# A change to a kernel

A Trainium2 kernel in raw Bass for eight cores. Each change is traced through the code before it is run; then its result is given, and at the end why.

## The inputs

From the reference program:

~~~python
D_MODEL = 2048
BATCH = 4
SEQ = 2048
DEPTH = 1
DEC_BATCH = 128
DEC_SEQ = 4
PAST_LEN = 16384
MIX_WIDTH = D_MODEL
C_CONV = MIX_WIDTH // 2
C_POOL = MIX_WIDTH - C_CONV
CONV_HEADS = 8
CONV_HEAD_DIM = C_CONV // CONV_HEADS
CONV_WIDTH = 31
POOL_WINDOWS = (2, 4, 8, 16)
N_POOL_GROUPS = len(POOL_WINDOWS)
POOL_GROUP = C_POOL // N_POOL_GROUPS
MAX_WINDOW = max(POOL_WINDOWS)
D_FF = 4 * D_MODEL
N_META = 16
EPS = 1e-6
def setup_inputs(seed: int = 0) -> dict:
    key = jax.random.key(seed)
    ks = jax.random.split(key, 20)
    f32 = jnp.float32
    n = lambda k, s, sc: jax.random.normal(k, s, f32) * sc
    return {
        "x_prompt": n(ks[0], (BATCH, SEQ, D_MODEL), 1.0),
        "x_sample": n(ks[1], (DEC_BATCH, DEC_SEQ, D_MODEL), 1.0),
        "state_conv": n(ks[2], (DEPTH, DEC_BATCH, CONV_WIDTH - 1, C_CONV), 0.5),
        "state_pool": n(ks[3], (DEPTH, DEC_BATCH, MAX_WINDOW - 1, C_POOL), 1.0),
        "meta_tokens": n(ks[4], (N_META, D_MODEL), 1.0),
        "norm_mix_g": 1.0 + n(ks[5], (DEPTH, D_MODEL), 0.02),
        "w_in": n(ks[6], (DEPTH, D_MODEL, 2 * C_CONV + C_POOL), D_MODEL ** -0.5),
        "w_dw": n(ks[7], (DEPTH, CONV_WIDTH, C_CONV), CONV_WIDTH ** -0.5),
        "b_dw": n(ks[8], (DEPTH, C_CONV), 0.02),
        "conv_ln_g": 1.0 + n(ks[9], (DEPTH, C_CONV), 0.02),
        "conv_ln_b": n(ks[10], (DEPTH, C_CONV), 0.02),
        "w_pool": n(ks[11], (DEPTH, N_POOL_GROUPS, POOL_GROUP, POOL_GROUP), POOL_GROUP ** -0.5),
        "pool_scale": 1.0 + n(ks[12], (DEPTH, C_POOL), 0.1),
        "w_out": n(ks[13], (DEPTH, C_CONV + C_POOL, D_MODEL), (C_CONV + C_POOL) ** -0.5),
        "norm_ffn_g": 1.0 + n(ks[14], (DEPTH, D_MODEL), 0.02),
        "w_up": n(ks[15], (DEPTH, D_MODEL, D_FF), D_MODEL ** -0.5),
        "w_down": n(ks[16], (DEPTH, D_FF, D_MODEL), D_FF ** -0.5),
        "final_norm_g": 1.0 + n(ks[17], (D_MODEL,), 0.02),
    }
~~~

## The kernel

This version passes the check below. Parts that the changes do not touch are left out, as marked.

~~~python
import contextlib
import numpy as np
import concourse.bass as bass
import concourse.mybir as mybir
from concourse.bass_utils import run_bass_kernel_spmd
F32 = mybir.dt.float32
BF16 = mybir.dt.bfloat16
AF = mybir.ActivationFunctionType
ALU = mybir.AluOpType
D = 2048
NPR = 1024
NH = 30
NS = 64
NSEQ = 16
PC = NH + NPR
NCOL = PC + NS
NTOK = NPR + NS
CC = 1024
DFF = 8192
EPS = 1e-6
WINDOWS = (2, 4, 8, 16)
UW = 1608
RW = 1600
XW = PC + NSEQ * 19
NR = 9
ARENA_BYTES = 212800
def bc(ap, dims):
    return bass.AP(ap.tensor, ap.offset, [list(ap.ap[0])] + [list(d) for d in dims])
TB = [(0, 512), (512, 512), (1024, 94)]
TBK = [(0, 512), (512, 512), (1024, 64)]
NG, GF = 4, 16
CA, CB0, CC0 = (448, 640), (0, 320), (320, 128)
PASS_A = [(960, 128), (448, 512)]
ROWS_C = [(0, 4), (4, 4), (8, 4), (12, 3), (15, 1)]
NLATE = 7
def up_blocks(g, f):
    return (1, 2, 0) if (g, f) == (NG - 1, GF - 1) else (0, 1, 2)
FIRST = [("g", 0), ("a", 0), ("g", 1), ("a", 1), ("g", 2)]
MAIN = [("x", 7), ("x", 6), ("cv", 0), ("g", 3), ("ln", 0), ("a", 3), ("cv", 1), ("x", 5), ("ln", 1), ("g", 4),
# ... lines 40 to 42 left out
CHUNKS = FIRST + [("a", 2)] + [it for it in MAIN if it[0] in "gax"]
MIXED = [("a", 2, 0), ("g", 0, 2), ("a", 2, 1), ("a", 0, 2), ("g", 1, 2), ("a", 1, 2), ("g", 2, 2), ("a", 2, 2)]
ROW = {"a": 0, "g": CC, "x": 2 * CC}
GATE_ORDER = [(j, tb) for tb in range(3) for j in range(3)] + [(j, tb) for j in range(3, 8) for tb in range(3)]
def build():
    nc = bass.Bass("TRN2", target_bir_lowering=False)
    dr = lambda n, s, k="ExternalInput": nc.dram_tensor(n, s, F32, kind=k).ap()
    xs0_d = dr("xs0", [8, 128, 1024])
    xs1_d = dr("xs1", [8, 128, 1024])
    xs2_d = dr("xs2", [128, 16 * 94])
    xr_d = dr("xr", [4, 128, 4 * NTOK])
    win_d = dr("w_in", [24, 128, D])
    wout_d = dr("w_out", [16, 128, D])
# ... lines 56 to 61 left out
    i32_d = dr("i32", [128, 32])
    uch_d = dr("uch", [8, 128, NSEQ * 34])
    xph_d = dr("xph", [8, 128, NSEQ * 19])
    sc_d = dr("sc", [NSEQ, 30, CC])
    sp_d = dr("sp", [NSEQ, 15, CC])
    y_d = dr("y", [128, 16, NTOK], "ExternalOutput")
    uo_d = dr("uo", [128, 8 * 94], "ExternalOutput")
    xo_d = dr("xo", [128, 8 * 94], "ExternalOutput")
    nch_d = dr("nch", [NSEQ, 26, CC], "ExternalOutput")
    nph_d = dr("nph", [NSEQ, 11, CC], "ExternalOutput")
    with contextlib.ExitStack() as st:
        arena = st.enter_context(nc.sbuf_tensor("arena", [128, ARENA_BYTES // 4], F32))
        psum = st.enter_context(nc.psum_tensor("psum", [128, 8, 512], F32))
        sem = lambda n: st.enter_context(nc.semaphore(n))
        def view(off, dtype, nelem):
            nb = nelem * (4 if dtype == F32 else 2)
            assert off % 4 == 0 and nb % 4 == 0 and off + nb <= ARENA_BYTES, (off, nb)
            v = arena[:, off // 4:(off + nb) // 4]
            return v if dtype == F32 else v.bitcast(dtype)
        cur = [0]
        def alloc(nbytes):
            o = cur[0]
            cur[0] += (nbytes + 31) // 32 * 32
            return o
# ... lines 86 to 89 left out
        o_xfp = alloc(8 * 94 * 4)
        o_ring = alloc(NR * 4096)
        o_ht = alloc(16 * NCOL * 2)
        o_hc = alloc(16 * NTOK * 2)
        o_p = alloc(32768 + 3 * UW * 2)
        o_z = alloc(8 * NTOK * 4 + 3 * 2048 + NTOK * 4)
        assert cur[0] <= ARENA_BYTES, cur[0]
        o_u = o_p + 32768
        o_c32 = o_z + 4 * RW * 2 + 64
        o_v = o_c32 + 2 * NTOK * 4
        o_cb = o_v + NTOK * 4
        o_wt = o_cb + 2 * NTOK * 2
        o_sig = o_wt + 2 * 2048
        assert o_sig + 2 * NCOL * 4 <= o_z + 8 * NTOK * 4 + 3 * 2048 + NTOK * 4
        onesf = view(o_onesf, F32, 128)
        onesb = view(o_onesb, BF16, 128)
        GV = view(o_gv, F32, 48).rearrange("p (k c) -> p k c", k=3)
        PRM = view(o_prm, F32, 32).rearrange("p (j k) -> p j k", j=8)
        TAP = view(o_tap, F32, 256).rearrange("p (j k) -> p j k", j=8)
        I32 = view(o_i32, F32, 32)
        EPSC = view(o_eps, F32, 1)
        WP = view(o_wp, BF16, 2048).rearrange("p (g k d) -> p g k d", g=4, k=2)
        RSB = view(o_rs, F32, NCOL)
        UFP = view(o_ufp, F32, 752).rearrange("p (j t) -> p j t", j=8)
        XFP = view(o_xfp, F32, 752).rearrange("p (j t) -> p j t", j=8)
        RING = [view(o_ring + s * 4096, BF16, D) for s in range(NR)]
        W16 = [r.rearrange("p (c e) -> p c e", c=16) for r in RING]
        WL = [view(o_ht + i * 4096, BF16, D) for i in range(NLATE)]
        WL16 = [r.rearrange("p (c e) -> p c e", c=16) for r in WL]
        HT = view(o_ht, BF16, 16 * NCOL).rearrange("p (c t) -> p c t", c=16)
        H2T = view(o_ht, BF16, 16 * NTOK).rearrange("p (c t) -> p c t", c=16)
        HC = view(o_hc, BF16, 16 * NTOK).rearrange("p (c t) -> p c t", c=16)
        AT = view(o_hc, BF16, 16 * NTOK).rearrange("p (c t) -> p c t", c=16)
        XS0 = view(o_hc, F32, 16 * 512).rearrange("p (c t) -> p c t", c=16)
        XS1 = view(o_p, F32, 16 * 512).rearrange("p (c t) -> p c t", c=16)
        XS2 = view(o_z, F32, 16 * 94).rearrange("p (c t) -> p c t", c=16)
        SQA = [view(o_z + 6016 + s * 2048, F32, 512) for s in range(4)]
        SQ2 = view(o_z + 6016 + 8192, F32, 16 * 94)
        ACCA = view(o_z + 6016 + 8192 + 6016, F32, NCOL)
        XB = [view(o_p + s * XW * 4, F32, XW) for s in range(2)]
        SAB = [view(o_p + (2 + s) * XW * 4, F32, XW) for s in range(2)]
        PD = [view(o_p + 4 * XW * 4 + s * XW * 2, BF16, XW) for s in range(4)]
        U = [view(o_u + s * UW * 2, BF16, UW) for s in range(3)]
        R = [view(o_z + q * RW * 2, BF16, RW) for q in range(4)]
        C32 = [view(o_c32 + s * NTOK * 4, F32, NTOK) for s in range(2)]
        V = view(o_v, F32, NTOK)
        CB = view(o_cb, BF16, NTOK)
        CSQ = view(o_cb + NTOK * 2, BF16, NTOK)
        WT = [view(o_wt + s * 2048, BF16, 1024).rearrange("p (q k m) -> p q k m", q=4, k=8) for s in range(2)]
        SIG = [view(o_sig + s * NCOL * 4, F32, NCOL) for s in range(2)]
        X1 = [view(o_p + d * NTOK * 4, F32, NTOK) for d in range(8)] + [view(o_z + d * NTOK * 4, F32, NTOK) for d in range(8)]
        X1Q = [view(o_p, F32, 4 * NTOK), view(o_p + 16 * NTOK, F32, 4 * NTOK), view(o_z, F32, 4 * NTOK), view(o_z + 16 * NTOK, F32, 4 * NTOK)]
        RR = [view(o_z + 8 * NTOK * 4 + s * 2048, F32, 512) for s in range(3)]
        SQL = [view(o_z + 8 * NTOK * 4 + s * 2560, F32, 640) for s in range(2)]
        ACC = view(o_z + 8 * NTOK * 4 + 3 * 2048, F32, NTOK)
        ACC4 = ACC[:, 512:1024]
        def bank(b, n=512):
            return psum[:, b, 0:n]
        units, RANK = {}, {}
        reader_of, count = [], {"act": 0, "dve": 0}
        def unit(name, engine):
            units[name] = len(reader_of)
            count[engine] += 1
            reader_of.append((engine, count[engine]))
            RANK[name] = count[engine]
        for kind, j in FIRST[:2]:
            unit((kind, j, 0), "dve")
        unit(("ss", 0, 0), "act")
        for kind, j in FIRST[2:]:
            unit((kind, j, 0), "dve")
        for kind, j in FIRST:
# ... lines 161 to 165 left out
        for kind, j in MAIN:
            for tb in range(3):
                if kind in "gax":
                    unit((kind, j, tb), "dve")
                if kind == "cv":
                    unit((kind, j, tb), "act")
                if kind == "ln":
# ... lines 173 to 177 left out
        WO_ORDER = [(d, tb) for d in range(14) for tb in range(3)] + [(d, tb) for tb in range(3) for d in (14, 15)]
        for d, tb in WO_ORDER:
            unit(("wo", d, tb), "dve")
        for g in range(NG):
            for f in range(GF):
                for tb in up_blocks(g, f):
                    if g == 0 and f == 0:
                        unit(("ss", 1, tb), "act")
                    unit(("up", g, f, tb), "dve")
# ... lines 187 to 201 left out
        unit(("ss", 2, 3), "act")
        def done(name):
            return units[name] + 1
        LAST = [done((kind, j, 2)) for kind, j in CHUNKS]
        LAST += [done(("wo", d, 2)) for d in range(16)]
        for g in range(NG):
            LAST += [done(("up", g, f, up_blocks(g, f)[2])) for f in range(GF)]
            if g < NG - 1:
                LAST += [done(("dn", g, d, 2)) for d in range(16)]
        BLK_WO, BLK_UP = 24, 40
        GI = {jt: n + 1 for n, jt in enumerate(GATE_ORDER)}
        RSI = {}
        for k in range(3):
            for tb in range(3):
                RSI[(k, tb)] = 3 * k + tb + 1
        RSI[(2, 1)], RSI[(2, 2)], RSI[(2, 0)], RSI[(2, 3)] = 7, 8, 9, 10
        s_unit = sem("unit_done")
        s_read = {"act": sem("act_read_bank"), "dve": sem("dve_read_bank")}
        s_w = [sem("w_in%d" % i) for i in range(NR)]
        s_wl = [sem("w_late_in%d" % i) for i in range(NLATE)]
        s_x0 = [sem("x0_in%d" % i) for i in range(8)]
        s_x1 = [sem("x1_in%d" % i) for i in range(8)]
        s_x2 = sem("x2_in")
        s_gv, s_par, s_wp = sem("gv_in"), sem("par_in"), sem("wp_in")
        s_hist = [sem("hist_in%d" % i) for i in range(3)]
        s_xh = [sem("xhist_in%d" % i) for i in range(2)]
        s_xr = [sem("xr_in%d" % i) for i in range(7)]
        s_r = sem("r_in")
        s_const = sem("const_ready")
        s_sq, s_acc = sem("square"), sem("sum_step")
        s_hta, s_htd = sem("ht_act"), sem("ht_dve")
        s_ln0, s_rs = sem("ln_of_ss"), sem("rs_ready")
        s_sig, s_sgr = sem("sigmoid"), sem("sig_rs")
        s_u, s_xb, s_pstep, s_pool = sem("u_done"), sem("xb_done"), sem("pool_step"), sem("pool_done")
        s_wt, s_cb, s_m2 = sem("wt_ready"), sem("cb_ready"), sem("mu_sq")
        s_lv, s_rstd, s_z, s_sg, s_ct = sem("ln_v"), sem("rstd"), sem("z_ready"), sem("silu_gate"), sem("ct_ready")
        s_h2, s_at = sem("h2_ready"), sem("at_done")
        s_y, s_out, s_copy = sem("y_ready"), sem("y_out"), sem("hist_out")
        s_yg = sem("y_times_g")
        def sync_program():
            eng = nc.sync
            eng.dma_start(out=GV, in_=gv_d.rearrange("p (k c) -> p k c", k=3)).then_inc(s_gv, 16)
            for i in range(8):
# ... lines 245 to 247 left out
            for i in range(8):
                eng.dma_start(out=XS1[:, 2 * i:2 * i + 2, :], in_=xs1_d[i].rearrange("p (c t) -> p c t", c=2)).then_inc(s_x1[i], 16)
            eng.dma_start(out=PRM, in_=prm_d.rearrange("p (j k) -> p j k", j=8)).then_inc(s_par, 16)
            eng.dma_start(out=TAP, in_=tap_d.rearrange("p (j k) -> p j k", j=8)).then_inc(s_par, 16)
            eng.dma_start(out=I32, in_=i32_d).then_inc(s_par, 16)
            def load_xhist(k):
                if k == 0:
                    eng.wait_ge(s_acc, 34)
                    eng.wait_ge(s_hta, 16)
                if k >= 2:
                    eng.wait_ge(s_pool, k - 1)
                eng.dma_start(out=XB[k % 2][:, PC:XW], in_=xph_d[7 - k]).then_inc(s_xh[k % 2], 16)
            def load_r(j):
                eng.wait_ge(s_read["dve"], max(RANK[("a", j, tb)] for tb in range(3)))
                eng.wait_ge(s_u, j + 1)
                if j >= 1:
                    eng.wait_ge(s_unit, done(("cv", j - 1, 2)))
                for q in range(4):
                    eng.dma_start(out=R[q], in_=bc(U[j % 3][32 * q:32 * q + 32, :], [[2, 4], [1, RW]])).then_inc(s_r, 16)
            load_xhist(0)
            load_xhist(1)
            load_r(0)
            for kind, j in MAIN:
                if kind == "cv" and j < 7:
                    load_r(j + 1)
                if kind == "x" and 7 - j + 1 >= 2 and j > 0:
                    load_xhist(7 - j + 1)
            eng.wait_ge(s_pool, 8)
            for d in range(4):
                eng.dma_start(out=X1[d], in_=xr_d[0, :, NTOK * d:NTOK * d + NTOK]).then_inc(s_xr[d], 16)
            eng.wait_ge(s_unit, done(("pm", 0, 1, 2)))
            eng.wait_ge(s_r, 64 * 8)
            eng.dma_start(out=X1Q[1], in_=xr_d[1]).then_inc(s_xr[4], 16)
            eng.wait_ge(s_ct, 8)
            eng.dma_start(out=X1Q[2], in_=xr_d[2]).then_inc(s_xr[5], 16)
            eng.dma_start(out=X1Q[3], in_=xr_d[3]).then_inc(s_xr[6], 16)
            eng.wait_ge(s_unit, done(("wo", 15, 2)))
            eng.dma_start(out=uo_d, in_=UFP.rearrange("p j t -> p (j t)")).then_inc(s_out, 16)
            eng.dma_start(out=xo_d, in_=XFP.rearrange("p j t -> p (j t)")).then_inc(s_out, 16)
            eng.dma_start(out=nch_d, in_=sc_d[:, 4:30, :]).then_inc(s_copy, 16)
            eng.dma_start(out=nph_d, in_=sp_d[:, 4:15, :]).then_inc(s_copy, 16)
            n_out = 2
            for k, (c0, n) in enumerate((CA, CB0)):
                for d in range(0, 16, 2):
                    eng.wait_ge(s_y, 16 * k + d + 2)
                    src = X1Q[d // 4].rearrange("p (d t) -> p d t", d=4)[:, d % 4:d % 4 + 2, c0:c0 + n]
                    eng.dma_start(out=y_d[:, d:d + 2, c0:c0 + n], in_=src).then_inc(s_out, 16)
# ... lines 295 to 303 left out
        def gpsimd_program():
            eng = nc.gpsimd
            def load_w(b):
                if b < BLK_WO:
                    kind, j = CHUNKS[b]
                    src = win_d[b]
                elif b < BLK_UP:
                    src = wout_d[b - BLK_WO]
                else:
                    g, i = divmod(b - BLK_UP, 32)
                    src = wup_d[16 * g + i] if i < 16 else wdn_d[16 * g + i - 16]
                if b >= NR:
                    eng.wait_ge(s_unit, LAST[b - NR])
                eng.dma_start(out=RING[b % NR], in_=src).then_inc(s_w[b % NR], 16)
            def load_hist(j):
                if j >= 3:
                    eng.wait_ge(s_r, 64 * (j - 2))
                eng.dma_start(out=U[j % 3][:, PC:PC + NSEQ * 34], in_=uch_d[j]).then_inc(s_hist[j % 3], 16)
            def sig_times_rs(j, tb):
                c0, n = TB[tb]
                eng.wait_ge(s_sig, GI[(j, tb)])
                eng.tensor_tensor(out=SIG[j % 2][:, c0:c0 + n], in0=SIG[j % 2][:, c0:c0 + n], in1=RSB[:, c0:c0 + n], op=ALU.mult
                                  ).then_inc(s_sgr, 1)
            load_w(0)
            eng.memset(onesf, 1.0).then_inc(s_const, 1)
            eng.memset(onesb, 1.0 / 128.0).then_inc(s_const, 1)
            eng.memset(EPSC, EPS).then_inc(s_const, 1)
            for s in range(3):
                eng.memset(U[s][:, PC + NSEQ * 34:UW], 0.0).then_inc(s_const, 1)
            eng.wait_ge(s_x0[4], 16)
            load_w(1)
            eng.wait_ge(s_x0[7], 16)
            for b in range(2, 5):
                load_w(b)
            for j, tb in GATE_ORDER[:2]:
                sig_times_rs(j, tb)
            eng.wait_ge(s_x1[4], 16)
            load_w(5)
            eng.wait_ge(s_x1[7], 16)
            load_w(6)
            for j in range(3):
                load_hist(j)
            load_w(7)
            load_w(8)
            eng.dma_start(out=WP, in_=wpool_d.rearrange("p (g k d) -> p g k d", g=4, k=2)).then_inc(s_wp, 16)
            for j, tb in GATE_ORDER[2:9]:
                sig_times_rs(j, tb)
            eng.wait_ge(s_r, 64)
            for n in range(6):
                load_w(NR + n)
            n = 6
            for kind, j in MAIN:
                if kind == "g":
                    for tb in range(3):
                        sig_times_rs(j, tb)
                if kind in "gax":
                    load_w(NR + n)
                    n += 1
                if kind == "cv" and j + 3 < 8:
                    load_hist(j + 3)
            for b in range(NR + n, 168 - NLATE):
                load_w(b)
            eng.wait_ge(s_unit, done(("up", NG - 1, GF - 1, 0)))
            for i in range(NLATE):
                eng.dma_start(out=WL[i], in_=wdn_d[64 - NLATE + i]).then_inc(s_wl[i], 16)
        def tensor_program():
            eng = nc.tensor
            def begin(name):
                n = units[name]
                if n >= 8:
                    engine, rank = reader_of[n - 8]
                    eng.wait_ge(s_read[engine], rank)
                return n % 8
            def weights(b):
                eng.wait_ge(s_w[b % NR], 16 * (b // NR + 1))
                return b % NR
            def proj(name, slot, tb):
                c0, n = TB[tb]
                b = begin(name)
                for c in range(16):
                    ins = eng.matmul(bank(b, n), W16[slot][:, c, :], HT[:, c, c0:c0 + n], start=(c == 0), stop=(c == 15))
                ins.then_inc(s_unit, 1)
            def sum_squares(k, tb, src, steps):
                c0, n = (TBK if k else TB)[tb]
                b = begin(("ss", k, tb))
                eng.wait_ge(s_acc, steps)
                eng.matmul(bank(b, n), onesf, src[:, c0:c0 + n], start=True, stop=True).then_inc(s_unit, 1)
            eng.wait_ge(s_const, 6)
            slot = weights(0)
            b = begin((FIRST[0][0], FIRST[0][1], 0))
            for c in range(16):
                if c % 2 == 0:
                    eng.wait_ge(s_hta, c // 2 + 1)
                else:
                    eng.wait_ge(s_htd, c // 2 + 1)
                ins = eng.matmul(bank(b), W16[slot][:, c, :], HT[:, c, 0:512], start=(c == 0), stop=(c == 15))
            ins.then_inc(s_unit, 1)
            for n in range(1, 5):
                kind, j = FIRST[n]
# ... lines 403 to 405 left out
            for c in range(16):
                if c % 2 == 0:
                    eng.wait_ge(s_hta, 8 + c // 2 + 1)
                else:
                    eng.wait_ge(s_htd, 9 + c // 2 + 1)
                for n in range(5):
                    kind, j = FIRST[n]
                    b = begin((kind, j, 1)) if c == 0 else units[(kind, j, 1)] % 8
                    ins = eng.matmul(bank(b), W16[n][:, c, :], HT[:, c, 512:1024], start=(c == 0), stop=(c == 15))
                    if c == 15:
                        ins.then_inc(s_unit, 1)
            sum_squares(0, 1, ACCA, 34)
            sum_squares(0, 2, ACCA, 34)
            slot = weights(5)
            for name in MIXED:
                proj(name, CHUNKS.index(name[:2]), name[2])
            def conv(j):
                eng.wait_ge(s_wt, j + 1)
                eng.wait_ge(s_r, 64 * (j + 1))
                for tb, (c0, n) in enumerate(TBK):
                    b = begin(("cv", j, tb))
                    for k in range(8):
                        o = c0 + 8 * (k // 2) + k % 2
                        for q in range(4):
                            dst = psum[32 * q:32 * q + 32, b, 0:n]
                            if tb < 2:
                                rhs = R[q][:, o:o + n]
                            else:
                                dst = dst.rearrange("p (s t) -> p s t", s=NSEQ)
                                rhs = bc(R[q][:, PC - 1024 + o:], [[34, NSEQ], [1, 4]])
                            ins = eng.matmul(dst, WT[j % 2][:, q, k, :], rhs, start=(k == 0), stop=(k == 7))
                    ins.then_inc(s_unit, 1)
            def layer_norm(j):
                eng.wait_ge(s_cb, 6 * j + 6)
                for tb, (c0, n) in enumerate(TBK):
                    b = begin(("mu", j, tb))
                    eng.matmul(bank(b, n), onesb, CB[:, c0:c0 + n], start=True, stop=True).then_inc(s_unit, 1)
                    b = begin(("e2", j, tb))
                    eng.matmul(bank(b, n), onesb, CSQ[:, c0:c0 + n], start=True, stop=True).then_inc(s_unit, 1)
            def pool_mm(gi):
                eng.wait_ge(s_wp, 16)
                eng.wait_ge(s_pool, 8 - 2 * gi)
                for tb, (c0, n) in enumerate(TBK):
                    for oc in range(2):
                        b = begin(("pm", gi, oc, tb))
                        for kc in range(2):
                            src = PD[(7 - 2 * gi - kc) % 4]
                            if tb < 2:
                                out, rhs = bank(b, n), src[:, NH + c0:NH + c0 + n]
                            else:
                                out = bank(b, n).rearrange("p (s t) -> p s t", s=NSEQ)
                                rhs = bc(src[:, PC + 15:], [[19, NSEQ], [1, 4]])
                            ins = eng.matmul(out, WP[:, gi, kc, oc * 128:(oc + 1) * 128], rhs, start=(kc == 0), stop=(kc == 1))
                        ins.then_inc(s_unit, 1)
            def out_part(d, tb, slot, chunks, first, last):
                c0, n = TBK[tb]
                b = begin(("wo", d, tb)) if first else units[("wo", d, tb)] % 8
                for c in chunks:
                    ins = eng.matmul(bank(b, n), W16[slot][:, c, :], HC[:, c, c0:c0 + n], start=(first and c == chunks[0]),
                                     stop=(last and c == chunks[-1]))
                if last:
                    ins.then_inc(s_unit, 1)
            most = [0, 1, 2, 3, 4, 5, 6] + list(range(10, 16))
            n = 6
            for kind, j in MAIN:
                if kind in "gax":
                    slot = weights(n)
                    n += 1
                    for tb in range(3):
                        proj((kind, j, tb), slot, tb)
                if kind == "cv":
                    conv(j)
                if kind == "ln":
                    layer_norm(j)
                if kind == "pm" and j > 0:
                    pool_mm(j)
            eng.wait_ge(s_ct, 7)
# ... lines 483 to 485 left out
            pool_mm(0)
            out_part(0, 2, BLK_WO % NR, most, True, False)
            for tb in range(3):
                out_part(1, tb, weights(BLK_WO + 1), most, True, False)
            eng.wait_ge(s_ct, 8)
            eng.wait_ge(s_read["act"], RANK[("pm", 0, 1, 2)])
            for d in range(2):
                for tb in range(3):
                    out_part(d, tb, (BLK_WO + d) % NR, [7, 8, 9], False, True)
            for d, tb in WO_ORDER[6:]:
                out_part(d, tb, weights(BLK_WO + d) if tb == 0 else (BLK_WO + d) % NR, list(range(16)), True, True)
            for g in range(NG):
                for f in range(GF):
                    slot = weights(BLK_UP + 32 * g + f)
                    for tb in up_blocks(g, f):
                        c0, n = TBK[tb]
                        if g == 0 and f == 0:
                            sum_squares(1, tb, ACC, ACC_STEP[(1, 15, tb)])
                            eng.wait_ge(s_h2, WO_ORDER.index((15, tb)) + 1)
                        b = begin(("up", g, f, tb))
                        for c in range(16):
                            ins = eng.matmul(bank(b, n), W16[slot][:, c, :], H2T[:, c, c0:c0 + n], start=(c == 0), stop=(c == 15))
                        ins.then_inc(s_unit, 1)
                if g < NG - 1:
                    for d in range(16):
                        slot = weights(BLK_UP + 32 * g + 16 + d)
                        for tb, (c0, n) in enumerate(TBK):
# ... lines 513 to 515 left out
                            for f in range(16):
                                ins = eng.matmul(bank(b, n), W16[slot][:, f, :], AT[:, f, c0:c0 + n], start=(f == 0), stop=(f == 15))
                            ins.then_inc(s_unit, 1)
            def last_block(d):
                i = d - (16 - NLATE)
                if i < 0:
                    return W16[weights(BLK_UP + 32 * (NG - 1) + 16 + d)]
                eng.wait_ge(s_wl[i], 16)
                return WL16[i]
            def last_down(out, wd, c0, n):
                for f in range(16):
                    ins = eng.matmul(out, wd[:, f, :], AT[:, f, c0:c0 + n], start=(f == 0), stop=(f == 15))
                return ins
            def last_squares(k, c0, n, steps):
                b = begin(("ss", 2, k))
                eng.wait_ge(s_acc, steps)
                eng.matmul(bank(b, n), onesf, ACC[:, c0:c0 + n], start=True, stop=True).then_inc(s_unit, 1)
            for d in range(16):
                wd = last_block(d)
                for k, (c0, n) in enumerate(PASS_A):
                    if d == 0:
                        eng.wait_ge(s_at, 48 * NG - 1 + k)
                    b = begin(("da", d, k))
                    last_down(bank(b, n), wd, c0, n).then_inc(s_unit, 1)
            for d in range(16):
                wd = last_block(d)
                c0, n = CB0
                b = begin(("db", d))
                last_down(bank(b, n), wd, c0, n).then_inc(s_unit, 1)
                if d == 1:
                    for k in range(2):
                        last_squares(1 + k, *PASS_A[k], ACC_A)
            c0, n = CC0
            def rows_c(q):
                d0, nd = ROWS_C[q]
                b = begin(("dc", q))
                for i in range(nd):
                    ins = last_down(bank(b)[:, n * i:n * i + n], last_block(d0 + i), c0, n)
                    if q == 0 and i == 2:
                        last_squares(0, *CB0, ACC_B)
                ins.then_inc(s_unit, 1)
            for q in range(4):
                rows_c(q)
            b = begin(("ss", 2, 3))
            eng.wait_ge(s_acc, ACC_C)
            for i in range(4):
                eng.matmul(bank(b, n), onesf, ACC4[:, n * i:n * i + n], start=(i == 0), stop=False)
            rows_c(4)
            eng.wait_ge(s_sq, SQ_LAST[("c", 3)])
            for i in range(3):
                eng.matmul(bank(b, n), onesf, SQL[1][:, n * i:n * i + n], start=False, stop=False)
            eng.wait_ge(s_sq, SQ_LAST[("c", 4)])
            eng.matmul(bank(b, n), onesf, SQL[0][:, 0:n], start=False, stop=True).then_inc(s_unit, 1)
        ACC_STEP, SQ_STEP = {}, {}
        na, ns = 34, 33
        for d, tb in WO_ORDER:
            ns += 1
            SQ_STEP[(1, d, tb)] = ns
            if d > 0:
                na += 1
            ACC_STEP[(1, d, tb)] = na
        SQ_LAST, ACC_LAST = {}, {}
        for k, rows, added in (("a", 16, 16), ("b", 16, 16), ("c", 5, 3)):
# ... lines 579 to 584 left out
        ACC_A, ACC_B, ACC_C = ACC_LAST[("a", 15)], ACC_LAST[("b", 15)], ACC_LAST[("c", 2)]
        def scalar_program():
            eng = nc.scalar
            def got(name):
                eng.wait_ge(s_unit, done(name))
                return units[name] % 8
            def rsqrt_row(k, tb):
                c0, n = (TBK if k else TB)[tb]
                i = RSI[(k, tb)]
                b = got(("ss", k, tb))
                eng.activation(out=RSB[:, c0:c0 + n], in_=bank(b, n), func=AF.Ln, scale=1.0 / D, bias=EPSC).then_inc(s_read["act"], 1)
                eng.wait_ge(s_read["act"], RANK[("ss", k, tb)])
                eng.activation(out=RSB[:, c0:c0 + n], in_=RSB[:, c0:c0 + n], func=AF.Exp, scale=-0.5).then_inc(s_rs, 1)
            def prepare(tb, src, s_in, base):
                for c in range(16):
# ... lines 600 to 603 left out
                    if c == 0:
                        dst = ACCA[:, 512 * tb:512 * tb + 512]
                    else:
                        dst = SQA[c % 4]
                        if c >= 5:
                            eng.wait_ge(s_acc, (0 if tb == 0 else 19) + c - 4)
                        elif tb == 1:
                            eng.wait_ge(s_acc, 15)
                    eng.activation(out=dst, in_=src[:, c, :], func=AF.Square).then_inc(s_sq, 1)
            def sigmoid(j, tb):
                c0, n = TB[tb]
                eng.wait_ge(s_read["dve"], RANK[("g", j, tb)])
                eng.activation(out=SIG[j % 2][:, c0:c0 + n], in_=SIG[j % 2][:, c0:c0 + n], func=AF.Sigmoid).then_inc(s_sig, 1)
            tables = lambda name: eng.preload_act_table_set(name)
            LOGEXP, SIGM = "natural_log_exp_and_others", "sigmoid_and_others"
# ... lines 619 to 638 left out
            def conv_out(j):
                bias = PRM[:, j, 0:1]
                if j >= 2:
                    eng.wait_ge(s_ct, j - 1)
                if j >= 1:
                    eng.wait_ge(s_unit, done(("e2", j - 1, 2)))
                for tb, (c0, n) in enumerate(TBK):
                    b = got(("cv", j, tb))
                    eng.activation(out=CB[:, c0:c0 + n], in_=bank(b, n), func=AF.Identity, bias=bias).then_inc(s_cb, 1)
                    eng.activation(out=CSQ[:, c0:c0 + n], in_=bank(b, n), func=AF.Square, bias=bias).then_inc(s_cb, 1)
                    eng.activation(out=C32[j % 2][:, c0:c0 + n], in_=bank(b, n), func=AF.Identity, bias=bias
                                   ).then_inc(s_read["act"], 1)
            def norm_stats(j):
                if j >= 1:
                    eng.wait_ge(s_ct, j)
                for tb, (c0, n) in enumerate(TBK):
                    b = got(("mu", j, tb))
                    eng.activation(out=V[:, c0:c0 + n], in_=bank(b, n), func=AF.Square).then_inc(s_m2, 1)
                tables(LOGEXP)
                eng.wait_ge(s_read["dve"], RANK[("e2", j, 2)])
                eng.activation(out=V, in_=V, func=AF.Ln, bias=EPSC).then_inc(s_lv, 1)
                eng.wait_ge(s_lv, j + 1)
                eng.activation(out=V, in_=V, func=AF.Exp, scale=-0.5).then_inc(s_rstd, 1)
                tables(SIGM)
            def silu_gate(j):
                eng.wait_ge(s_z, j + 1)
                eng.activation(out=V, in_=C32[j % 2], func=AF.Sigmoid, bias=PRM[:, j, 2:3]).then_inc(s_sg, 1)
# ... lines 666 to 688 left out
            def square(k, d, tb):
                c0, n = TBK[tb]
                i = SQ_STEP[(k, d, tb)]
                if d == 0:
                    dst = ACC[:, c0:c0 + n]
                else:
                    dst = RR[i % 3][:, 0:n]
                    if i > 36:
                        eng.wait_ge(s_acc, ACC_BEFORE[i - 3])
                eng.activation(out=dst, in_=X1[d][:, c0:c0 + n], func=AF.Square).then_inc(s_sq, 1)
            ACC_BEFORE = {i: ACC_STEP[key] for key, i in SQ_STEP.items()}
# ... lines 700 to 705 left out
            for g in range(NG):
                for f in range(GF):
                    for i, tb in enumerate(up_blocks(g, f)):
                        c0, n = TBK[tb]
                        k = 48 * g + 3 * f + i
                        if g == 0 and f == 0:
                            rsqrt_row(1, tb)
                        eng.wait_ge(s_read["dve"], RANK[("up", g, f, tb)])
                        eng.activation(out=AT[:, f, c0:c0 + n], in_=RR[k % 3][:, 0:n], func=AF.Square).then_inc(s_at, 1)
            def last_rsqrt(k, c0, n):
                b = got(("ss", 2, k))
                eng.activation(out=RSB[:, c0:c0 + n], in_=bank(b, n), func=AF.Ln, scale=1.0 / D, bias=EPSC).then_inc(s_read["act"], 1)
                eng.wait_ge(s_read["act"], RANK[("ss", 2, k)])
                eng.activation(out=RSB[:, c0:c0 + n], in_=RSB[:, c0:c0 + n], func=AF.Exp, scale=-0.5).then_inc(s_rs, 1)
            def last_square(k, i, src, dst):
                if i >= 3:
                    eng.wait_ge(s_acc, ACC_LAST[(k, i - 2)])
                eng.activation(out=dst, in_=src, func=AF.Square).then_inc(s_sq, 1)
            eng.wait_ge(s_at, 192)
            for d in range(16):
                c0, n = CA
                eng.wait_ge(s_read["dve"], RANK[("da", d, 1)])
                last_square("a", d, X1[d][:, c0:c0 + n], SQL[d % 2] if d else ACC[:, c0:c0 + n])
            eng.wait_ge(s_acc, ACC_A)
            for d in range(16):
                c0, n = CB0
                eng.wait_ge(s_read["dve"], RANK[("db", d)])
                last_square("b", d, X1[d][:, c0:c0 + n], SQL[d % 2][:, 0:n] if d else ACC[:, c0:c0 + n])
                if d == 1:
                    for k in range(2):
# ... lines 736 to 738 left out
            def times_g(d0, nd):
                for d in range(d0, d0 + nd):
                    eng.activation(out=X1[d][:, c0:c0 + n], in_=X1[d][:, c0:c0 + n], func=AF.Identity, scale=GV[:, 2, d:d + 1]
                                   ).then_inc(s_yg, 1)
            for q, (d0, nd) in enumerate(ROWS_C):
                eng.wait_ge(s_read["dve"], RANK[("dc", q)])
                src = X1Q[d0 // 4].rearrange("p (d t) -> p d t", d=4)[:, d0 % 4:d0 % 4 + nd, c0:c0 + n]
                dst = SQL[q % 2][:, 0:n * nd] if q else ACC4
                last_square("c", q, src, dst.rearrange("p (d t) -> p d t", d=nd))
                if q == 0:
# ... lines 749 to 755 left out
        def vector_program():
            eng = nc.vector
            def got(name):
                eng.wait_ge(s_unit, done(name))
                return units[name] % 8
            acc_n = [0]
            def add_square(dst, src, i):
                eng.wait_ge(s_sq, i)
                if acc_n[0]:
                    eng.wait_ge(s_acc, acc_n[0])
                eng.tensor_tensor(out=dst, in0=dst, in1=src, op=ALU.add).then_inc(s_acc, 1)
                acc_n[0] += 1
            def prepare(tb, src, s_in, base):
                for c in range(16):
                    if tb == 1 and c == 8:
                        gate(2, 0)
                    if c % 2 == 1:
                        eng.wait_ge(s_in[c // 2], 16)
                        eng.tensor_scalar(out=HT[:, c, 512 * tb:512 * tb + 512], in0=src[:, c, :], scalar1=GV[:, 0, c:c + 1],
                                          scalar2=None, op0=ALU.mult).then_inc(s_htd, 1)
                    if c >= 1:
                        add_square(ACCA[:, 512 * tb:512 * tb + 512], SQA[c % 4], base + c + 1)
            def prepare_last():
                eng.wait_ge(s_x2, 16)
                eng.tensor_tensor(out=HT[:, :, 1024:NCOL], in0=XS2, in1=bc(GV[:, 0, :], [[1, 16], [0, 94]]), op=ALU.mult
                                  ).then_inc(s_htd, 1)
                for h in (8, 4, 2, 1):
                    eng.wait_ge(s_sq, 17)
                    eng.wait_ge(s_acc, acc_n[0])
                    dst = SQ2[:, 0:94 * h] if h > 1 else ACCA[:, 1024:NCOL]
                    eng.tensor_tensor(out=dst, in0=SQ2[:, 0:94 * h], in1=SQ2[:, 94 * h:188 * h], op=ALU.add).then_inc(s_acc, 1)
                    acc_n[0] += 1
            def gate(j, tb):
                c0, n = TB[tb]
                b = got(("g", j, tb))
                eng.wait_ge(s_rs, RSI[(0, tb)])
                if j >= 2:
                    eng.wait_ge(s_read["dve"], RANK[("a", j - 2, tb)])
                eng.tensor_tensor(out=SIG[j % 2][:, c0:c0 + n], in0=bank(b, n), in1=RSB[:, c0:c0 + n], op=ALU.mult
                                  ).then_inc(s_read["dve"], 1)
            def glu(j, tb):
                c0, n = TB[tb]
                b = got(("a", j, tb))
                eng.wait_ge(s_sgr, GI[(j, tb)])
                if j >= 3:
                    eng.wait_ge(s_r, 64 * (j - 2))
                if tb < 2:
                    eng.tensor_tensor(out=U[j % 3][:, c0:c0 + n], in0=bank(b, n), in1=SIG[j % 2][:, c0:c0 + n], op=ALU.mult
                                      ).then_inc(s_read["dve"], 1)
                else:
                    eng.tensor_tensor(out=UFP[:, j, :], in0=bank(b, 94), in1=SIG[j % 2][:, 1024:NCOL], op=ALU.mult
                                      ).then_inc(s_read["dve"], 1)
                    eng.wait_ge(s_read["dve"], RANK[("a", j, 2)])
                    eng.tensor_copy(U[j % 3][:, 1024:PC], UFP[:, j, 0:30])
                    eng.wait_ge(s_hist[j % 3], 16 * (j // 3 + 1))
                    eng.tensor_copy(bc(U[j % 3][:, PC + 30:], [[34, NSEQ], [1, 4]]),
                                    UFP[:, j, 30:94].rearrange("p (s t) -> p s t", s=NSEQ)).then_inc(s_u, 1)
            def pool_in(j, tb):
                c0, n = TB[tb]
                k = 7 - j
                b = got(("x", j, tb))
                if k >= 2:
                    eng.wait_ge(s_pool, k - 1)
                if tb < 2:
                    eng.tensor_tensor(out=XB[k % 2][:, c0:c0 + n], in0=bank(b, n), in1=RSB[:, c0:c0 + n], op=ALU.mult
                                      ).then_inc(s_read["dve"], 1)
                else:
                    eng.tensor_tensor(out=XFP[:, j, :], in0=bank(b, 94), in1=RSB[:, 1024:NCOL], op=ALU.mult
                                      ).then_inc(s_read["dve"], 1)
                    eng.wait_ge(s_read["dve"], RANK[("x", j, 2)])
                    eng.tensor_copy(XB[k % 2][:, 1024:PC], XFP[:, j, 0:30])
                    eng.wait_ge(s_xh[k % 2], 16 * (k // 2 + 1))
                    eng.tensor_copy(bc(XB[k % 2][:, PC + 15:], [[19, NSEQ], [1, 4]]),
                                    XFP[:, j, 30:94].rearrange("p (s t) -> p s t", s=NSEQ)).then_inc(s_xb, 1)
            pstep = [0]
            def pooling(j):
# ... lines 832 to 847 left out
                if k >= 4:
                    eng.wait_ge(s_unit, done(("pm", (11 - k) // 2, 1, 2)))
                eng.scalar_tensor_tensor(out=PD[k % 4][:, NH:XW], in0=src[:, NH:XW], scalar=1.0 / w, in1=X[:, NH:XW],
                                         op0=ALU.mult, op1=ALU.subtract).then_inc(s_pool, 1)
            def taps(j):
                if j >= 2:
                    eng.wait_ge(s_unit, done(("cv", j - 2, 2)))
                eng.tensor_tensor(out=WT[j % 2].rearrange("p q k m -> p (q k) m"), in0=bc(I32, [[0, 32], [1, 32]]),
                                  in1=bc(TAP[:, j, :], [[1, 32], [0, 32]]), op=ALU.mult).then_inc(s_wt, 1)
            def centre(j):
                for tb, (c0, n) in enumerate(TBK):
                    be = got(("e2", j, tb))
                    bm = units[("mu", j, tb)] % 8
                    eng.wait_ge(s_m2, 3 * j + tb + 1)
                    eng.wait_ge(s_read["act"], RANK[("cv", j, tb)])
                    eng.tensor_tensor(out=C32[j % 2][:, c0:c0 + n], in0=C32[j % 2][:, c0:c0 + n], in1=bank(bm, n), op=ALU.subtract
                                      ).then_inc(s_read["dve"], 1)
                    eng.tensor_tensor(out=V[:, c0:c0 + n], in0=bank(be, n), in1=V[:, c0:c0 + n], op=ALU.subtract
                                      ).then_inc(s_read["dve"], 1)
            def normalise(j):
                eng.wait_ge(s_rstd, j + 1)
                eng.wait_ge(s_read["dve"], RANK[("e2", j, 2)])
                eng.scalar_tensor_tensor(out=C32[j % 2], in0=C32[j % 2], scalar=PRM[:, j, 1:2], in1=V, op0=ALU.mult, op1=ALU.mult
                                         ).then_inc(s_z, 1)
            def silu(j):
                eng.wait_ge(s_sg, j + 1)
                eng.scalar_tensor_tensor(out=HC[:, j, :], in0=C32[j % 2], scalar=PRM[:, j, 2:3], in1=V, op0=ALU.add, op1=ALU.mult
                                         ).then_inc(s_ct, 1)
# ... lines 876 to 886 left out
            for kind, j, tb in MIXED:
                if kind == "g":
                    gate(j, tb)
                else:
                    glu(j, tb)
            eng.wait_ge(s_par, 48)
# ... lines 893 to 913 left out
            def mix_add(name, d, tb):
                c0, n = TBK[tb]
                b = got(name)
                eng.tensor_tensor(out=X1[d][:, c0:c0 + n], in0=bank(b, n), in1=X1[d][:, c0:c0 + n], op=ALU.add
                                  ).then_inc(s_read["dve"], 1)
            def take_square(k, d, tb):
                c0, n = TBK[tb]
                if d > 0:
                    i = SQ_STEP[(k, d, tb)]
                    add_square(ACC[:, c0:c0 + n], RR[i % 3][:, 0:n], i)
            for n, (d, tb) in enumerate(WO_ORDER):
                eng.wait_ge(s_xr[d if d < 4 else 3 + d // 4], 16)
                mix_add(("wo", d, tb), d, tb)
                if n >= 1:
                    take_square(1, *WO_ORDER[n - 1])
            take_square(1, *WO_ORDER[-1])
            for g in range(NG):
# ... lines 931 to 942 left out
                if g < NG - 1:
                    for d in range(16):
                        for tb in range(3):
                            eng.wait_ge(s_read["dve"], RANK[("dn", g - 1, d, tb) if g else ("wo", d, tb)])
                            mix_add(("dn", g, d, tb), d, tb)
            def last_add(name, d, c0, n):
                b = got(name)
                eng.tensor_tensor(out=X1[d][:, c0:c0 + n], in0=bank(b, n), in1=X1[d][:, c0:c0 + n], op=ALU.add
                                  ).then_inc(s_read["dve"], 1)
            def scale_out(d, c0, n, rs, name):
                eng.wait_ge(s_rs, rs)
                eng.wait_ge(s_sq, SQ_LAST[name])
                eng.scalar_tensor_tensor(out=X1[d][:, c0:c0 + n], in0=X1[d][:, c0:c0 + n], scalar=GV[:, 2, d:d + 1],
                                         in1=RSB[:, c0:c0 + n], op0=ALU.mult, op1=ALU.mult).then_inc(s_y, 1)
# ... lines 957 to 987 left out
            for q in range(4):
                x = X1Q[q].rearrange("p (d t) -> p d t", d=4)[:, :, c0:c0 + n]
                eng.wait_ge(s_rs, RSI[(2, 3)])
                eng.wait_ge(s_yg, 4 * q + 4)
                eng.tensor_tensor(out=x, in0=x, in1=bc(RSB[:, c0:c0 + n], [[0, 4], [1, n]]), op=ALU.mult).then_inc(s_y, 1)
        sync_program()
        gpsimd_program()
# ... lines 995 to 998 left out
_NC_CACHE = {}
# ... lines 1000 to 1067 left out
~~~

## The check

Each version is built for the chip and then run in the instruction-level simulator with its race detector on. The run must end, and the outputs must be finite and agree with the reference within bounds. A version can fail by a data race, a semaphore race, a deadlock, NaN or inf, wrong values, a read of memory that it has not written, or a refusal by the build. The simulator fills memory that was never written with NaN and refuses most reads of bytes that still belong to an earlier tile.

## Change 1, to the kernel above

~~~diff
--- before.py
+++ after.py
@@ -130,7 +130,10 @@
         SAB = [view(o_p + (2 + s) * XW * 4, F32, XW) for s in range(2)]
         PD = [view(o_p + 4 * XW * 4 + s * XW * 2, BF16, XW) for s in range(4)]
         U = [view(o_u + s * UW * 2, BF16, UW) for s in range(3)]
-        R = [view(o_z + q * RW * 2, BF16, RW) for q in range(4)]
+        R0 = [view(o_z + q * RW * 2, BF16, RW) for q in range(4)]
+        R1 = [view(o_hc + 6 * NTOK * 2 + q * RW * 2, BF16, RW) for q in range(4)]
+        RBUF = [R1 if j in (1, 3, 5) else R0 for j in range(8)]
+        RPREV = (None, None, 0, 1, 2, 3, 4, 6)
         C32 = [view(o_c32 + s * NTOK * 4, F32, NTOK) for s in range(2)]
         V = view(o_v, F32, NTOK)
         CB = view(o_cb, BF16, NTOK)
@@ -260,16 +263,18 @@
             def load_r(j):
                 eng.wait_ge(s_read["dve"], max(RANK[("a", j, tb)] for tb in range(3)))
                 eng.wait_ge(s_u, j + 1)
-                if j >= 1:
-                    eng.wait_ge(s_unit, done(("cv", j - 1, 2)))
+                if RPREV[j] is not None:
+                    eng.wait_ge(s_unit, done(("cv", RPREV[j], 2)))
                 for q in range(4):
-                    eng.dma_start(out=R[q], in_=bc(U[j % 3][32 * q:32 * q + 32, :], [[2, 4], [1, RW]])).then_inc(s_r, 16)
+                    eng.dma_start(out=RBUF[j][q], in_=bc(U[j % 3][32 * q:32 * q + 32, :], [[2, 4], [1, RW]])).then_inc(s_r, 16)
             load_xhist(0)
             load_xhist(1)
             load_r(0)
+            load_r(1)
+            load_r(2)
             for kind, j in MAIN:
-                if kind == "cv" and j < 7:
-                    load_r(j + 1)
+                if kind == "a":
+                    load_r(j)
                 if kind == "x" and 7 - j + 1 >= 2 and j > 0:
                     load_xhist(7 - j + 1)
             eng.wait_ge(s_pool, 8)
@@ -349,9 +354,7 @@
             for j, tb in GATE_ORDER[2:9]:
                 sig_times_rs(j, tb)
             eng.wait_ge(s_r, 64)
-            for n in range(6):
-                load_w(NR + n)
-            n = 6
+            n = 0
             for kind, j in MAIN:
                 if kind == "g":
                     for tb in range(3):
@@ -429,10 +432,10 @@
                         for q in range(4):
                             dst = psum[32 * q:32 * q + 32, b, 0:n]
                             if tb < 2:
-                                rhs = R[q][:, o:o + n]
+                                rhs = RBUF[j][q][:, o:o + n]
                             else:
                                 dst = dst.rearrange("p (s t) -> p s t", s=NSEQ)
-                                rhs = bc(R[q][:, PC - 1024 + o:], [[34, NSEQ], [1, 4]])
+                                rhs = bc(RBUF[j][q][:, PC - 1024 + o:], [[34, NSEQ], [1, 4]])
                             ins = eng.matmul(dst, WT[j % 2][:, q, k, :], rhs, start=(k == 0), stop=(k == 7))
                     ins.then_inc(s_unit, 1)
             def layer_norm(j):
@@ -551,16 +554,16 @@
                 b = begin(("dc", q))
                 for i in range(nd):
                     ins = last_down(bank(b)[:, n * i:n * i + n], last_block(d0 + i), c0, n)
-                    if q == 0 and i == 2:
+                    if q == 0 and i == 1:
                         last_squares(0, *CB0, ACC_B)
                 ins.then_inc(s_unit, 1)
             for q in range(4):
                 rows_c(q)
+            rows_c(4)
             b = begin(("ss", 2, 3))
             eng.wait_ge(s_acc, ACC_C)
             for i in range(4):
                 eng.matmul(bank(b, n), onesf, ACC4[:, n * i:n * i + n], start=(i == 0), stop=False)
-            rows_c(4)
             eng.wait_ge(s_sq, SQ_LAST[("c", 3)])
             for i in range(3):
                 eng.matmul(bank(b, n), onesf, SQL[1][:, n * i:n * i + n], start=False, stop=False)
~~~

### Trace

1. The diff in order.
 - Views: `R` becomes `R0` at `o_z` and `R1` at `o_hc + 6 * NTOK * 2`; `RBUF` and `RPREV` are new tables.
 - `load_r`: the wait on `("cv", j - 1, 2)` becomes a wait on `RPREV[j]`, absent for j = 0 and 1; the target becomes `RBUF[j][q]`; `s_r` stays a single semaphore.
 - `sync_program`: `load_r(1)` and `load_r(2)` are issued at the start, later ones at each `("a", j)`.
 - `gpsimd_program`: the six early `load_w(NR + n)` calls go; n starts at 0.
 - `conv`: `rhs` reads `RBUF[j][q]`.
 - Tail of the tensor program: `last_squares(0, ...)` after i == 1; `rows_c(4)` ahead of `begin(("ss", 2, 3))`.

2. Where does `R1` lie? NTOK = 1088, so an HC chunk is 2176 bytes and the offset is 13056. Four views of 3200 bytes reach 25856, inside the 34816 bytes of `o_hc`. They overlap HC chunks 6 to 11, and the old `XS0`, which fills 32768 bytes from `o_hc`. No allocation is added. The views are full 128-partition BF16, written by DMA and read by the tensor engine from SBUF, which is legal for both.

3. Can `load_r(1)` overwrite `XS0` while it is still read? The load waits `s_u >= 2`, from `glu(1, 2)` on the vector engine, after matmuls over HT. The first projection waits `s_hta` and `s_htd` for all 16 chunks of block 0, and `sum_squares` waits on `s_acc`, whose adds wait for the squares. The reads of `XS0` therefore precede this load.

4. Is each R buffer free when it is refilled? `RBUF` gives R0 to j = 0, 2, 4, 6, 7 and R1 to j = 1, 3, 5. `RPREV` = (None, None, 0, 1, 2, 3, 4, 6): j = 2 waits conv 0, j = 3 waits conv 1, j = 6 waits conv 4, j = 7 waits conv 6. Every previous user of the same buffer is named. On reuse of the buffers themselves the table is right.

5. Do HC writes meet `R1`? `silu(6)` writes chunk 6 after conv 6, past conv 5, the last R1 user. Chunks 8 to 11 belong to the pool results, whose place relative to conv 5 depends on the left-out part of `MAIN` and the left-out evacuation. That point stays open.

6. Now the count on `s_r`. Each `load_r` issues four DMAs with `.then_inc(s_r, 16)`, so 64 per j. Consumers are `conv(j)` with `s_r >= 64 * (j + 1)`, `glu(j)` for j >= 3 with `64 * (j - 2)`, `load_hist`, and the gpsimd line `eng.wait_ge(s_r, 64)`. In the old code, `load_r(1)` waited for `("cv", 0, 2)`, and conv 0 itself waited `s_r >= 64`. Thus only one group of four was in flight at a time, and 64 meant exactly that group.

7. What orders `load_r(1)` after the completion of `load_r(0)` now? Its waits are `s_read["dve"]` for a 1, and `s_u >= 2`. Both come from `glu(1, tb)`, which waits on `s_unit` and on `s_sgr` through GI[(1, 2)]. The gpsimd engine produces the nine `GATE_ORDER[:9]` products before it reaches `eng.wait_ge(s_r, 64)`, so that wait lies after them. `glu` tests `s_r` only for j >= 3. No path from the completion of the first four DMAs to the issue of the second four is found.

8. Does the shared sync queue supply that order? The DMA page of the Trainium skill says completion is not FIFO per issuing engine, and warns that two DMAs in flight on one semaphore let a wait pass before the earlier one has landed. Eight DMAs can thus be pending on `s_r`, for 128 counts. A value of 64 can be, for example, 48 from group 0 and 16 from group 1. Then `conv(0)` would read `R0[3]` while its DMA still writes, and `load_hist(3)` would overwrite `U[0]` while it is still a source.

9. Could the data path still hide this? `glu(1, 2)` follows `glu(0, 2)` by only the `("g", 1, 2)` gate in `MIXED`, while a group copies four 128-partition blocks of 1600 BF16 elements. Overlap is plausible in time, and in any case there is no ordering edge. `load_r(2)` waits for conv 0, but conv 0's own wait of 64 is the ambiguous one. `conv(1)` waits 128, which later loads also reach: `load_r(2)` needs only conv 0, so group 2 can be in flight beside group 1, and 128 is ambiguous too.

10. Weights: does the shorter lookahead stall forever? Item m of `MAIN` among g, a, x uses chunk 6 + m. Chunks 6, 7, 8 are loaded before the loop, and gpsimd at item m loads 9 + m after `LAST[m]`. For m = 3, `("g", 3)` uses chunk 9, loaded at item 0. A gpsimd `sig_times_rs` at item m needs chunk 6 + m, loaded at item m - 3. At the end n = 18, and `range(27, 161)` continues without a gap. No cycle appears here.

11. Sync order: `load_r(2)` blocks until conv 0, which follows x 7 and x 6 on the tensor engine; both have their histories from `load_xhist(0)` and `load_xhist(1)`. `load_r(3)` at `("a", 3)` waits conv 1, ahead of x 5, whose history came from the x 6 item. Later trips depend on the left-out `MAIN` lines and are not settled.

12. Tail. `("ss", 2, 3)` is the last unit created, so `rows_c(4)` before its `begin` keeps the order of `s_unit`, and the accumulation in its own bank opens later with the same operands. Moving `last_squares(0)` to i == 1 leaves its increment before that of dc 0. `ACC_B` adds precede and do not depend on dc 0. The matmul between rows 1 and 2 of dc 0 uses another bank, so its `start=True` clears no bits in the bank of dc 0.

13. Weighing: the buffer table, weight loop and tail show no fault. Two spots in unseen `MAIN` stay open. The certain fault is `s_r`: `load_r(0)` and `load_r(1)` count unordered on one semaphore, and waits of 64 and 128 can be met by different increments. It is met at the very first groups, on any schedule where the detector looks at ordering rather than timing. The forecast is a semaphore race, with the data race on `R0` or `U[0]` as its consequence and second choice.

Verdict before the run: it fails with a semaphore race (chance of passing: 7 in 100).

### Result

The version failed with a semaphore race.

~~~text
SemaphoreRace: Pool (I-234) waits for semaphore $151 r_in >= 64, which can be met by SP (I-71) (incremented it to 16), SP (I-72) (incremented it to 32), SP (I-73) (incremented it to 48), SP (I-74) (incremented it to 64) and also by SP (I-77) (incremented it to 80), SP (I-78) (incremented it to 96), SP (I-79) (incremented it to 112), SP (I-80) (incremented it to 128): on hardware the wait may pass after either.
~~~

## Trying a fix

Steps 6 to 8 found it: I-71 to I-74 are group 0's increments to 64, I-77 to I-80 group 1's to 128. `load_r` must wait for every earlier group before issuing another; that one wait also cures `conv`, `glu` and `load_hist`, and keeps both buffers.

~~~diff
--- before.py
+++ after.py
@@ -264,4 +264,6 @@
                 eng.wait_ge(s_read["dve"], max(RANK[("a", j, tb)] for tb in range(3)))
                 eng.wait_ge(s_u, j + 1)
+                if j >= 1:
+                    eng.wait_ge(s_r, 64 * j)
                 if RPREV[j] is not None:
                     eng.wait_ge(s_unit, done(("cv", RPREV[j], 2)))
~~~

Before group j is issued, the sync engine has seen 64 * j, so its increments follow all those that a wait for 64 * j counts. Totals stay at 512. The new wait needs only DMAs already issued, so it adds no cycle. Risks left are hidden ones: `load_r(j)` now blocks at each a item of the partly unseen `MAIN`, and pool results could reach HC chunks 10 and 11 before conv 5. The chosen tables suggest both were considered. Chance of passing: 77 in 100.

The patched version passed the check.

The run confirms that the wait on `64 * j` removes the ambiguity; the patched version was not run on a chip. It cures the fault with more order than the data needs: two groups never overlap, even into different buffers, while loading ahead of a conv stays. For j = 7 the wait repeats what conv 6 ensures. The change's own waits could already block `load_r(j)` at an a item; the patch adds one more wait there. That the tables "suggest both were considered" guesses at left-out lines.

## Why change 1 failed

A threshold on a shared semaphore names one group only if every later increment is ordered after the wait, or after the increments that the wait counts. Before the change the second held: `load_r(j)` waited for `("cv", j - 1, 2)`, and that conv had itself waited for `s_r >= 64 * j`.

On a chip, the DMA page of the Trainium skill's warning applies: `conv(0)` could read a partly written R0 (not run).

The trace in hindsight. The forecast was right, and steps 6 and 7 decided it. Step 10 errs in its example: `MAIN` begins x 7, x 6, cv 0, g 3, ln 0, a 3, so `("g", 3)` is item 2 and uses chunk 8, loaded before the loop, while item 3 is `("a", 3)`, which uses chunk 9; its conclusion stands. Step 6's list of consumers omits the sync wait `eng.wait_ge(s_r, 64 * 8)`, which does not alter the cause. Steps 5 and 11 left `MAIN` open as unprinted. The patched version keeps the same buffers, places of the `load_r` calls, weight loop and tail, so its pass settles those doubts for the simulator only, and with the added order in place.

To carry over. When a second buffer lets two DMA groups be in flight, check whether they still count on one semaphore and whether the wait that was removed was what kept each threshold unambiguous.
